# A change to a kernel

A Trainium2 kernel in Tile for eight cores. Each change is traced through the code before it is run; then its result is given, and at the end why.

## The inputs

From the reference program:

~~~python
D_MODEL = 1024
BATCH = 1
SEQ = 512
DEPTH = 1
CHUNK = 64
N_META = 16
LEAD_PAD = CHUNK - N_META
A_HEADS = 16
A_KV_HEADS = 4
A_GROUP = A_HEADS // A_KV_HEADS
A_HEAD_DIM = 64
WINDOW = 128
WINDOW_CHUNKS = WINDOW // CHUNK
G_HEADS = 8
G_DK = 128
G_DV = 128
CONV_K = 4
FFN_HIDDEN = -(-8 * D_MODEL // (3 * 256)) * 256
ALPHA = (2 * DEPTH) ** 0.25
BETA_INIT = (8 * DEPTH) ** -0.25
A_Q = A_HEADS * A_HEAD_DIM
A_KV = A_KV_HEADS * A_HEAD_DIM
G_QK = G_HEADS * G_DK
G_VW = G_HEADS * G_DV
SPLITS = (A_Q, A_KV, A_KV, G_QK, G_QK, G_VW, G_VW, G_HEADS, G_HEADS, D_MODEL, D_MODEL)
SPLIT_IDX = [int(i) for i in np.cumsum(SPLITS)[:-1]]
PROJ_WIDTH = int(sum(SPLITS))
CONV_CH = 2 * G_QK + G_VW
kernel_name = "hybrid_swa_sink_gdn_gated_merge_deepnorm"
_drawn_inputs = setup_float32
def setup_float32(seed: int = 0) -> dict:
    key = jax.random.key(0)
    ks = jax.random.split(key, 24)
    f32 = jnp.float32
    def nrm(k, shape, scale):
        return jax.random.normal(k, shape, f32) * scale
    dt = jnp.exp(jax.random.uniform(ks[9], (DEPTH, G_HEADS), f32, math.log(1e-3), math.log(1e-1)))
    return {
        'x': nrm(ks[0], (BATCH, SEQ, D_MODEL), 1.0),
        'meta': nrm(ks[1], (N_META, D_MODEL), 1.0),
        'ln_in_g': 1.0 + nrm(ks[2], (D_MODEL,), 0.02),
        'ln_in_b': nrm(ks[3], (D_MODEL,), 0.02),
        'w_in': nrm(ks[4], (DEPTH, D_MODEL, PROJ_WIDTH), D_MODEL ** -0.5),
        'b_in': nrm(ks[5], (DEPTH, PROJ_WIDTH), 0.02),
        'attn_sinks': nrm(ks[6], (DEPTH, A_HEADS), 1.0),
        'conv_w': nrm(ks[7], (DEPTH, CONV_K, CONV_CH), CONV_K ** -0.5),
        'a_log': jnp.log(jax.random.uniform(ks[8], (DEPTH, G_HEADS), f32, 1.0, 16.0)),
        'dt_bias': dt + jnp.log(-jnp.expm1(-dt)),
        'gdn_norm_g': 1.0 + nrm(ks[10], (DEPTH, G_DV), 0.02),
        'w_branch_a': nrm(ks[11], (DEPTH, A_Q, D_MODEL), BETA_INIT * A_Q ** -0.5),
        'w_branch_b': nrm(ks[12], (DEPTH, G_VW, D_MODEL), BETA_INIT * G_VW ** -0.5),
        'w_out': nrm(ks[13], (DEPTH, D_MODEL, D_MODEL), BETA_INIT * D_MODEL ** -0.5),
        'b_out': nrm(ks[14], (DEPTH, D_MODEL), 0.02),
        'ln1_g': 1.0 + nrm(ks[15], (DEPTH, D_MODEL), 0.02),
        'ln1_b': nrm(ks[16], (DEPTH, D_MODEL), 0.02),
        'w_ffn_in': nrm(ks[17], (DEPTH, D_MODEL, 2 * FFN_HIDDEN), D_MODEL ** -0.5),
        'w_ffn_out': nrm(ks[18], (DEPTH, FFN_HIDDEN, D_MODEL), BETA_INIT * FFN_HIDDEN ** -0.5),
        'ln2_g': 1.0 + nrm(ks[19], (DEPTH, D_MODEL), 0.02),
        'ln2_b': nrm(ks[20], (DEPTH, D_MODEL), 0.02),
    }
def setup_float32(seed=0):
    import zlib
    import numpy as np
    out = dict(_drawn_inputs(seed))
    spreads = {}
    factors = {'meta': 4.492,
     'ln_in_b': 2.799,
     'b_in': 8.0,
     'attn_sinks': 200.0,
     'gdn_norm_g': 27.684,
     'b_out': 3.285,
     'ln1_g': 2.746,
     'ln1_b': 2.758,
     'ln2_g': 22.744,
     'ln2_b': 23.696,
     'w_branch_a': 5.884}
    for name, (base, spread) in spreads.items():
        noise = np.random.default_rng([zlib.crc32(name.encode()), seed]).standard_normal(out[name].shape)
        drawn = base * np.exp(spread * noise) if base else spread * noise
        out[name] = __import__('jax').numpy.asarray(drawn.astype(out[name].dtype))
    for name, factor in factors.items():
        out[name] = (out[name] * factor).astype(out[name].dtype)
    return out
def setup_inputs():
    return {k: jnp.asarray(v).astype(jnp.bfloat16) for k, v in setup_float32(0).items()}
~~~

## The kernel

This version passes the check below. Parts that the changes do not touch are left out, as marked.

~~~python
from concourse import mybir
import concourse.bass as bass
BF = mybir.dt.bfloat16
F32 = mybir.dt.float32
AF = mybir.ActivationFunctionType
ALU = mybir.AluOpType
AX = mybir.AxisListType
GROUPS = [list(range(8))]
ALL = ("core_a", "core_b", "hbm")
ALPHA = 2.0 ** 0.25
NEG = -1.0e30
TAGS = {"w_k": ("w2k", 7), "w_v": ("w2k", 7), "w_q": ("w2k", 7), "w_aq": ("w2k", 7), "w_ga": ("w2k", 7), "w_gb": ("w2k", 7), "w_z": ("w2k", 7),
        "Y": ("Y", 4), "TT": ("TT", 4), "Tn": ("Tn", 2), "sg": ("sg", 2),
        "kTth": ("th", 2), "vTth": ("th", 2), "qTth": ("th", 2),
        "wakd": ("a2k", 3), "Qb": ("a2k", 3), "Pe": ("a2k", 3), "Pn": ("a2k", 3), "PT": ("a2k", 3),
        "tg": ("f2k", 2), "gb2": ("f2k", 2),
        "w_branch_a": ("w16k", 1), "part": ("w16k", 1), "tmpA": ("t1", 2), "t1": ("t1", 2)}
def input_shard_spec():
    return {"w_ffn_out": (None, ALL, None), "x": (None, ALL, None), "meta": (ALL, None), "attn_sinks": (None, ALL),
            "dt_bias": (None, ALL), "a_log": (None, ALL)}
# ... lines 21 to 30 stand in the diff
    def T(shape, dt=BF, name="t"):
        uid[0] += 1
        if name in TAGS:
            tag, n_ = TAGS[name]
            return sb.tile(shape, dt, name=f"{name}_{uid[0]}", tag=tag, bufs=n_)
        return sb.tile(shape, dt, name=f"{name}_{uid[0]}")
    def P(dt=F32, name="p", pool=None):
        uid[0] += 1
# ... lines 39 to 44 stand in the diff
        tc.add_manual_dep(inst.ins, on.ins.name, mybir.DependencyInfo(mybir.DependencyClass.Sync, mybir.DependencyReason.DATA), reason="hold")
# ... lines 46 to 56 stand in the diff
        dsts[f"fi{g}"] = fin[g][:]
    with tc.collective(replica_groups=GROUPS, shared_outs=list(dsts.values()), sems=len(dsts)) as cc:
        sem = dict(zip(dsts, cc.sems))
        def send(key, src, **pat):
            inc = cc.remote_dma_broadcast_einops(dsts[key], src, remote_sem=sem[key], **pat)
            cc.wait_inc(sem[key], inc, acquire=[dsts[key]])
# ... lines 63 to 65 left out
        rb = T([21, 128], name="rb")
        r1 = T([1, 256], name="r1")
        wz = T([128, 512], name="wz")
        V.memset(wz[:], 0.0)
        onesb = T([128, 128], BF, "onesb")
# ... lines 71 to 73 left out
        S.dma_start(out=xa[64:66, :], in_=ins["meta"][:, :])
        S.dma_start(out=rl[0:8, :], in_=ins["ln_in_g"].rearrange("(k p) -> k p", p=128))
        S.dma_start(out=rl[8:16, :], in_=ins["ln_in_b"].rearrange("(k p) -> k p", p=128))
        S.dma_start(out=r1[:, 66:67], in_=ins["dt_bias"][:, :])
        S.dma_start(out=r1[:, 67:68], in_=ins["a_log"][:, :])
        S.preload_act_table_set("natural_log_exp_and_others")
        ident = T([128, 128], BF, "ident")
        G.affine_select(ident[:], onesb[:], pattern=[[-1, 128]], compare_op=ALU.is_equal, fill=0.0, base=0, channel_multiplier=1)
        G.dma_start(out=ra[0:4, :], in_=b_in[0, 1536:1536 + 4096].rearrange("(k c) -> k c", c=1024)[:, bass.ds(pid * 128, 128)])
        G.dma_start(out=ra[4:16, :], in_=ins["conv_w"][0].rearrange("j (k c) -> j k c", c=1024)[:, :, bass.ds(pid * 128, 128)])
        G.dma_start(out=r1[:, 0:64], in_=b_in[0:1, bass.ds(kv * 64 + 1280, 64)])
# ... lines 85 to 88 left out
        def wload(col0, name):
            t_ = T([128, 8, 128], name=name)
            return t_, LD.dma_start(out=t_[:], in_=wsrc(pid * 128 + col0, 128))
        w_k, _ = wload(2560, "w_k")
        wv2 = T([128, 8, 66], name="wv2")
        LD.dma_start(out=wv2[:, :, 0:64], in_=wsrc(kv * 64 + 1280, 64))
        with nc.allow_non_contiguous_dma(reason="two columns"):
            for i_ in range(2):
                LD.dma_start(out=wv2[:, :, 64 + i_:65 + i_], in_=wsrc(pid + 5632 + 8 * i_, 1))
        eps5 = T([128, 1], F32, "eps5")
# ... lines 99 to 104 stand in the diff
        V.memset(negrow[:], NEG)
        bufs = {}
# ... lines 107 to 115 stand in the diff
        for hf in range(2):
            V.bn_stats(st[:, hf, :], xa[:, hf * 512:(hf + 1) * 512])
# ... lines 118 to 120 left out
        S.activation(lv[:, 0:1], mv[:, 1:2], AF.Ln, bias=eps5[0:66, :])
        S.activation(lv[:, 1:2], lv[:, 0:1], AF.Exp, scale=-0.5)
# ... lines 123 to 141 left out
        def hall(k):
            return H(k)[:, :, 0:64]
        def hmeta(k):
            return H(k)[:, :, 64:66]
        def htok(k, r_):
            return H(k)[:, r_, 0:64]
# ... lines 148 to 159 left out
        G.affine_select(NGi[:], zerob[:], pattern=[[1, 128]], compare_op=ALU.is_ge, fill=NEG, base=0, channel_multiplier=-1)
        def blockdiag(b, name):
            t_ = T([128, 128], BF, name)
            n = 128 // b
            G.affine_select(t_[:].rearrange("p (a b) -> p a b", b=b), onesb[:].rearrange("p (a b) -> p a b", b=b),
                            pattern=[[-b, n], [0, b]], compare_op=ALU.is_ge, fill=0.0, base=0, channel_multiplier=1)
            G.affine_select(t_[:].rearrange("p (a b) -> p a b", b=b), t_[:].rearrange("p (a b) -> p a b", b=b),
                            pattern=[[b, n], [0, b]], compare_op=ALU.is_ge, fill=0.0, base=b - 1, channel_multiplier=-1)
# ... lines 168 to 175 stand in the diff
        pair2, pair4 = T([128, 128], F32, "pair2"), T([128, 128], F32, "pair4")
        V.tensor_reduce(amod[:], ident[:].rearrange("p (r a) -> p a r", a=16), axis=AX.X, op=ALU.max)
# ... lines 178 to 180 left out
        V.tensor_reduce(am64[:], ident[:].rearrange("p (r a) -> p a r", a=64), axis=AX.X, op=ALU.max)
        V.tensor_scalar(pair2[:].rearrange("p (r a) -> p r a", a=64), am64[:].unsqueeze(1).to_broadcast([128, 2, 64]), 0.5, None, ALU.mult)
        V.tensor_reduce(am32[:], ident[:].rearrange("p (r a) -> p a r", a=32), axis=AX.X, op=ALU.max)
# ... lines 184 to 189 left out
        ca = T([128, 16], F32, "ca")
# ... lines 191 to 202 left out
        w_q, _ = wload(1536, "w_q")
        w_aq, _ = wload(0, "w_aq")
        w_ak = T([128, 8, 64], name="w_ak")
# ... lines 206 to 215 left out
        w_ga, _ = wload(5648, "w_ga")
        w_gb, _ = wload(6672, "w_gb")
        w_z, _ = wload(4608, "w_z")
        rw = T([1, 3, 1024], name="rw")
        for i_, n_ in enumerate(("b_out", "ln2_g", "ln2_b")):
# ... lines 221 to 227 left out
        Wa = wfull("w_branch_a")
# ... lines 229 to 240 left out
        def half(k, s):
            return H(k)[:, 4 * s:4 * s + 4, :]
        def proj_part(ps2, w, ks):
            r_ = None
            for s in range(2):
                for k in ks:
                    i_ = mm(ps2[s][:, 0:264], w[:, k, :], half(k, s), start=(k == 0), stop=(k == 7))
# ... lines 248 to 256 stand in the diff
                if t < 4:
                    for u in range(2):
                        mm(pavv[u * 64:(u + 1) * 64, t, :], htok(k, 2 * t + u), wv2[:, k, :], start=(k == 0), stop=False)
                else:
                    mm(pavv[:, t, :], hmr[:, k, :], wv2[:, k, :], start=(k == 0), stop=False)
            mm(pavv[:, t, 65:66], onesb[0:1, :], r1[:, 66:67], start=False, stop=False)
            mm(pavv[:, t, :], onesb[0:1, :], r1[:, 0:66], start=False, stop=True)
# ... lines 264 to 277 left out
        def evac_proj(n_, ps2, bcol, engs=(None, None)):
            b_ = bufs[n_]
            for s in range(2):
                src = ps2[s][:, 0:264].rearrange("p (r t) -> p r t", t=66)
                d_ = b_[:, 19 + 256 * s:19 + 256 * (s + 1)].rearrange("p (r t) -> p r t", t=64)
                m_ = b_[:, 3 + 8 * s:11 + 8 * s].rearrange("p (r t) -> p r t", t=2)
                if engs[s] is None:
                    V.tensor_scalar(d_, src[:, :, 0:64], bcol, None, ALU.add)
                    V.tensor_scalar(m_, src[:, :, 64:66], bcol, None, ALU.add)
                else:
                    S.activation(d_, src[:, :, 0:64], AF.Identity, bias=bcol)
                    S.activation(m_, src[:, :, 64:66], AF.Identity, bias=bcol)
        def conv(n_, jc, pool):
            c2 = [P(name="pc", pool=pool) for _ in range(2)]
            for s in range(2):
                for j in range(4):
                    mm(c2[s][:, 0:264], dg[:, j * 3 + jc, :], bufs[n_][:, 264 * s + j:264 * s + j + 264], start=(j == 0), stop=(j == 3))
            return c2
        def silu2(c2, name):
            th = T([128, 528], name=name + "th")
            o_ = T([128, 528], name=name)
            for s in range(2):
                c_ = slice(264 * s, 264 * s + 264)
                S.activation(th[:, c_], c2[s][:, 0:264], AF.Tanh, scale=0.5)
            for s in range(2):
                c_ = slice(264 * s, 264 * s + 264)
                V.scalar_tensor_tensor(o_[:, c_], th[:, c_], 1.0, c2[s][:, 0:264], ALU.add, ALU.mult)
            return o_
# ... lines 306 to 316 left out
        kT = silu2(ck, "kT")
# ... lines 318 to 327 left out
        def gbcast(mask, pool):
            p_ = P(name="pE", pool=pool)
# ... lines 330 to 336 left out
        eg = T([128, 3, 5], F32, "eg")
# ... lines 338 to 346 left out
        DmT = T([128, 4, 128], BF, "DmT")
# ... lines 348 to 351 left out
        def tl(a, t):
            return a[:, 16 + t * 128:16 + (t + 1) * 128]
# ... lines 354 to 370 left out
        for s in range(1, 2):
            for k in range(8):
                mm(pv2[s][:, 0:264], w_v[:, k, :], half(k, s), start=(k == 0), stop=(k == 7))
        cN, cV, cKb = sm[:, 10, :], sm[:, 11, :], sm[:, 12, :]
        V.scalar_tensor_tensor(cV, beta, 0.5, r[:], ALU.mult, ALU.mult)
        V.scalar_tensor_tensor(cN, cV, -2.0, r[:], ALU.mult, ALU.mult)
        V.tensor_tensor(cKb, cN, eg[:, 0, :], ALU.mult)
        sh = {}
        def bc4(c_):
# ... lines 380 to 506 stand in the diff
            nmx = T([128, 8], F32, "nmx")
            sme = T([128, 8], F32, "sme")
            def scores(gch):
                psc = PF(name="psc")
                for i, c in enumerate(gch):
                    lq = Qb[:, c, :, :].rearrange("p a b -> p (a b)")
                    o_ = i * 144
                    mm(psc[:, o_:o_ + 16], lq, akT[:, 0:16])
                    if c % 2:
                        mm(psc[:, o_ + 16:o_ + 144], lq, akT[:, 16 + (c - 1) * 64:16 + (c + 1) * 64])
                    else:
                        mm(psc[:, o_ + 16:o_ + 80], lq, akT[:, 16 + c * 64:16 + (c + 1) * 64])
                        if c == 0:
                            mm(psc[:, o_ + 80:o_ + 144], onesb[0:1, :], negrow[:])
                        else:
                            mm(psc[:, o_ + 80:o_ + 144], lq, akT[:, 16 + (c - 1) * 64:16 + c * 64])
                return psc
            def smax(gch, psc):
                n, g0 = len(gch), gch[0]
                V.tensor_reduce(mx[:, g0:g0 + n], psc[:, 0:n * 144].rearrange("p (n c) -> p n c", c=144), axis=AX.X, op=ALU.max)
                V.tensor_scalar(nmx[:, g0:g0 + n], mx[:, g0:g0 + n], snk[:], -1.0, ALU.max, ALU.mult)
# ... lines 528 to 549 stand in the diff
            Vmm = T([128, 8, 64], name="Vmm")
            cmask = bd[16][:].rearrange("p (c m) -> p c m", m=16)[:, :, 0]
            G.tensor_tensor(Vmm[:], Vmr[:].unsqueeze(1).to_broadcast([128, 8, 64]), cmask.unsqueeze(2).to_broadcast([128, 8, 64]), ALU.mult)
# ... lines 553 to 558 stand in the diff
            V.reciprocal(rden[:], den[:])
            Pn = T([128, 8, 128], name="Pn")
# ... lines 561 to 566 stand in the diff
            ppm = PF(BF, "ppm")
            PE.transpose(ppm[:, 0:128], Pm[:].rearrange("p a b -> p (a b)"), ident[:])
            yield
            PT = T([128, 8, 128], name="PT")
# ... lines 571 to 578 stand in the diff
                    o_ = pya[hh * 64:(hh + 1) * 64, c * 64:(c + 1) * 64]
# ... lines 580 to 601 stand in the diff
            return True
        def build_N(R, tiles, src, Dx):
            n = len(tiles)
            Nn = T([R, n, R], name="Nn")
            for i, t in enumerate(tiles):
                V.scalar_tensor_tensor(Nn[:, i, :], src[i], cN[0:R, t:t + 1], Dx[:, i, :], ALU.mult, ALU.mult)
            return Nn
        offm = {}
        def inverse(key, R, n, Nn, cp0, cp1, PP):
            I_ = ident[0:R, 0:R]
            W_ = n * R
            def bc(m_):
# ... lines 614 to 619 stand in the diff
            P1, P1T, A1T, NT = (T([R, n, R], name=x) for x in ("P1", "P1T", "A1T", "NT"))
            V.tensor_tensor(P1[:], Nn[:], bc(bd[8]), ALU.mult)
            yield
            V.tensor_tensor(P1T[:], v3(pt_), bc(bd[8]), ALU.mult)
            cps(NT[:], v3(pt_))
            V.tensor_tensor(A1T[:], P1T[:], bc(ident), ALU.add)
            offT = {}
            b = 8
            while b < R:
# ... lines 629 to 635 stand in the diff
                mm(pa[0:R, c], P1T[:, i, :], P1[:, i, :])
            yield
# ... lines 638 to 644 stand in the diff
                mm(pa[0:R, c], P2T[:, i, :], P2[:, i, :], start=False)
                mm(pb[0:R, c], I_, A1T[:, i, :], stop=False)
                mm(pb[0:R, c], P2[:, i, :], A1T[:, i, :], start=False)
            yield
            Y, TT = T([R, n, R], name="Y"), T([R, n, R], name="TT")
            cp0(Y[:], v3(pa))
            cp1(TT[:], v3(pb))
# ... lines 652 to 658 stand in the diff
                        mm(pa[0:R, c], TT[:, i, :], Y[:, i, :])
                    mm(pb[0:R, c], Y[:, i, :], TT[:, i, :])
                yield
                TT2 = T([R, n, R], name="TT")
                if not last:
                    Tn = T([R, n, R], name="Tn")
                    cp0(Tn[:], v3(pa))
                cp1(TT2[:], v3(pb))
# ... lines 667 to 670 left out
                pa = PP(name="pi")
# ... lines 672 to 679 left out
        inverse.out = {}
        for b in (8, 16, 32, 64):
            offm[b] = T([128, 128], BF, f"off{b}")
            G.tensor_tensor(offm[b][:], bd[2 * b][:], bd[b][:], ALU.subtract)
        fill(1)
        N0 = build_N(128, (0, 1), [pG[:, 0:128], pG[:, 128:256]], Dm[:, 0:2, :])
        g0 = inverse((128, 0), 128, 2, N0, cpv, cps, P)
        next(g0)
        N1 = build_N(128, (2, 3), [pG[:, 256:384], pG[:, 384:512]], Dm[:, 2:4, :])
        g1 = inverse((128, 1), 128, 2, N1, cps, cpv, P)
# ... lines 690 to 705 stand in the diff
        mm(pu[0:16, 0:128], TTm[:, 0, :], Vm[:])
        um = T([16, 128], name="um")
        S.copy(um[:], pu[0:16, 0:128])
        uw, ML, QT = {}, {}, {}
        pw = {}
        for t in range(4):
            pw[t] = P(name="puw")
            mm(pw[t][:, 0:256], TT2[t // 2][:, t % 2, :], VK[:, t, :])
# ... lines 714 to 720 left out
        for t in range(4):
            p2 = P(name="pml")
            if t < 3:
                mm(p2[:, 0:128], uw[t][:, 128:256], Kd[:, t, :])
            mm(p2[:, 128:256], qn[:, t, :], ident[:], stop=False)
            mm(p2[:, 128:256], uw[t][:, 128:256], AT[:, t, :], start=False)
            mq = T([128, 256], name="mq")
            if t < 3:
                (cpv if t % 2 else cps)(mq[:], p2[:, 0:256])
            else:
                cpv(mq[:, 128:256], p2[:, 128:256])
# ... lines 732 to 738 stand in the diff
        pos, frs = [], []
        def out_stats(t):
            S.activation(junk[:], pos[t][:, 0:128], AF.Square, accum_out=oss[:, t:t + 1])
            ve_ = T([128, 1], F32, "ve2")
            V.scalar_tensor_tensor(ve_[:], oss[:, t:t + 1], 1.0 / 128, eqc[:, t:t + 1], ALU.mult, ALU.add)
            fr = T([128, 1], F32, "fr")
# ... lines 745 to 751 stand in the diff
                mm(pS[:, 0:128], Kd[:, t, :], uw[t][:, 0:128], stop=False)
                mm(pS[:, 0:128], ML[t], St[:], start=False)
            po = P(name="po")
            mm(po[:, 0:128], AT[:, t, :], uw[t][:, 0:128], stop=False)
            mm(po[:, 0:128], QT[t], St[:], start=False)
            pos.append(po)
            if t < 3:
                S2 = T([128, 128], name="S")
                V.scalar_tensor_tensor(S2[:], St[:], eg[:, 2, t:t + 1], pS[:, 0:128], ALU.mult, ALU.add)
                St = S2
# ... lines 762 to 798 stand in the diff
            V.bn_aggr(e_[:, 0:2], st_[:])
# ... lines 800 to 805 stand in the diff
            rr = T([128, 3], F32, "rr")
            V.scalar_tensor_tensor(rr[:, 0:1], ms[:, 0:1], ms[:, 2:3], ms[:, 1:2], ALU.mult, ALU.add)
            if on_act:
                S.activation(rr[:, 1:2], rr[:, 0:1], AF.Ln)
                S.activation(rr[:, 2:3], rr[:, 1:2], AF.Exp, scale=-0.5)
            else:
                G.tensor_tensor(rr[:, 2:3], rr[:, 0:1], mhalf[:, 0:1], ALU.pow)
# ... lines 813 to 819 stand in the diff
        ph = P(BF, "ph")
        for j in range(4):
            PE.transpose(ph[:, j * 128:(j + 1) * 128], xn1[:, j * 128:(j + 1) * 128], ident[:])
        h1s = [T([128, 8, 32], name="h1s") for _ in range(2)]
        phv = ph[:, 0:512].rearrange("p (j h t) -> p h j t", j=4, h=2)
        for g in range(2):
            t1 = T([128, 8, 32], F32, "t1")
            V.tensor_tensor(t1[:].rearrange("p (h j) t -> p h j t", h=2), phv[:, :, :, g * 32:(g + 1) * 32],
                            cb[:, 5:13].rearrange("p (h j) -> p h j", h=2).unsqueeze(3).to_broadcast([128, 2, 4, 32]), ALU.mult)
            V.tensor_tensor(h1s[g][:], t1[:], cb[:, 13:21].unsqueeze(2).to_broadcast([128, 8, 32]), ALU.add)
            send(f"h1{g}", h1s[g][:].rearrange("p k t -> p (k t)"), repeat="R p f -> S p R f")
        pgb2 = PF(name="pgb2")
        for q in range(4):
            qs = slice(q * 32, (q + 1) * 32)
            for v_ in range(2):
# ... lines 835 to 840 stand in the diff
        def ffn_in(g, f):
            R = 128 if f < 2 else 96
            fs = slice(f * 128, f * 128 + R)
            hg = h1T[g][:].rearrange("p r (k i a) -> p k i r a", k=8, i=2)
            pgg, puu = P(name="pgg"), P(name="puu")
            for k in range(8):
                mm(pgg[0:R, 0:256], wfg[:, k, fs], hg[:, k], start=(k == 0), stop=(k == 7))
            sg = T([128, 256], F32, "sg")
            S.activation(sg[0:R, :], pgg[0:R, 0:256], AF.Silu)
            for k in range(8):
                mm(puu[0:R, 0:256], wfu[:, k, fs], hg[:, k], start=(k == 0), stop=(k == 7))
            V.tensor_tensor(act[g][0:R, f, :], puu[0:R, 0:256], sg[0:R, :], ALU.mult)
        def ffn_out(g):
            pf_ = {}
            for i in range(2):
                for hf in range(2):
                    p_ = PF(name="pf")
                    for f in range(3):
                        R = 128 if f < 2 else 96
# ... lines 860 to 878 left out
        def fin_norm(g, on_act):
            pfin = pfins[g]
            mean, rstd = ln_comb(pfin[:, 0:256], pair4, on_act, lambda m_: V.scalar_tensor_tensor(ys[g][:], pfin[:, 0:256], m_, gb2[:, 0:256], ALU.subtract, ALU.mult))
            yb_ = T([128, 256], BF, "yb_")
            V.scalar_tensor_tensor(yb_[:], ys[g][:], rstd, gb2[:, 256:512], ALU.mult, ALU.add)
            send(f"fi{g}", yb_[:], repeat="R p f -> S p R f")
        ys = [T([128, 256], F32, "y") for _ in range(2)]
        for f in range(3):
            ffn_in(0, f)
# ... lines 888 to 896 stand in the diff
        fin_res(1)
# ... lines 898 to 904 left out
~~~

## The check

Each version is built for the chip and then run in the instruction-level simulator with its race detector on. The run must end, and the outputs must be finite and agree with the reference within bounds. A version can fail by a data race, a semaphore race, a deadlock, NaN or inf, wrong values, a read of memory that it has not written, or a refusal by the build. The simulator fills memory that was never written with NaN and refuses most reads of bytes that still belong to an earlier tile. Tile gives a tile its slot at its first write; tiles of one tag take their slots in the order in which the code first writes them, while other ready work may be reordered; a deadlock over slots is found when the kernel is built.

## Change 1, to the kernel above

~~~diff
--- before.py
+++ after.py
@@ -21,10 +21,10 @@
 def kernel(tc, ins, outs):
     nc = tc.nc
     pid = nc.partition_id()
-    with tc.sbuf_pool(name="sb", bufs=1) as sb, tc.psum_pool(name="ps", bufs=5) as psm, \
-            tc.psum_pool(name="pf", bufs=3) as psf, tc.manual_schedule():
-        build(tc, nc, pid, ins, outs[0], sb, psm, psf)
-def build(tc, nc, pid, ins, out, sb, psm, psf):
+    with tc.sbuf_pool(name="sb", bufs=1) as sb, tc.psum_pool(name="ps", bufs=4) as psm, \
+            tc.psum_pool(name="pf", bufs=2) as psf, tc.psum_pool(name="pd", bufs=2) as psd, tc.manual_schedule():
+        build(tc, nc, pid, ins, outs[0], sb, psm, psf, psd)
+def build(tc, nc, pid, ins, out, sb, psm, psf, psd):
     w_in, b_in = ins["w_in"], ins["b_in"]
     V, S, G, PE, LD = nc.vector, nc.scalar, nc.gpsimd, nc.tensor, nc.sync
     uid = [0]
@@ -39,6 +39,8 @@
         return (pool or psm).tile([128, 512 if dt == F32 else 1024], dt, name=f"{name}_{uid[0]}", tag="bank")
     def PF(dt=F32, name="f"):
         return P(dt, name, psf)
+    def PD(dt=F32, name="d"):
+        return P(dt, name, psd)
     def mm(o, l, r, start=True, stop=True, **kw):
         return PE.matmul(o, l, r, start=start, stop=stop, **kw)
     def after(inst, on):
@@ -46,11 +48,11 @@
     cps = lambda o_, i_: S.copy(o_, i_)
     cpv = lambda o_, i_: V.tensor_copy(o_, i_)
     hA, hB = T([128, 8, 264], name="hA"), T([128, 8, 264], name="hB")
-    rcv, ybr = T([128, 8, 192], name="rcv"), T([128, 8, 64], name="ybr")
+    rya, rgt, ybr = T([128, 8, 64], name="rya"), T([128, 8, 128], name="rgt"), T([128, 8, 64], name="ybr")
     h1T = [T([128, 8, 256], name="h1T") for _ in range(2)]
     prc = [h[:].rearrange("p r f -> p (r f)")[:, 0:2048].rearrange("p (i c) -> p i c", i=2) for h in (hA, hB)]
     fin = h1T
-    dsts = {"hA": hA[:], "hB": hB[:], "rcv": rcv[:], "ybr": ybr[:]}
+    dsts = {"hA": hA[:], "hB": hB[:], "rya": rya[:], "rgt": rgt[:], "ybr": ybr[:]}
     for g in range(2):
         dsts[f"h1{g}"] = h1T[g][:]
         dsts[f"pr{g}"] = prc[g].rearrange("p i c -> p (i c)")
@@ -99,6 +101,8 @@
         V.memset(eps5[:], 1e-5)
         mhalf = T([128, 16], F32, "mhalf")
         V.memset(mhalf[:], -0.5)
+        mhalf2, mtmp = T([128, 16], F32, "mhalf2"), T([128, 16], F32, "mtmp")
+        V.memset(mhalf2[:], 2.0)
         zerob = T([128, 128], BF, "zerob")
         V.memset(zerob[:], 0.0)
         negrow = T([1, 64], BF, "negrow")
@@ -107,9 +111,12 @@
         for n_ in "kvq":
             bufs[n_] = T([128, 531], name="cb" + n_)
             V.memset(bufs[n_][:, 0:3], 0.0)
-        warm = PF(name="warm")
-        for i in range(11):
-            mm(warm[:], wz[:, 0:128], wz[:])
+        warm = PD(name="warm")
+        def spin(n, w=512):
+            for _ in range(n):
+                mm(warm[:, 0:w], wz[:, 0:128], wz[:, 0:w])
+        spin(11)
+        spin(16, 128)
         pl = P(BF, "pl")
         PE.transpose(pl[:, 0:16], rl[:], ident[0:16, 0:16])
         st = T([66, 2, 6], F32, "st")
@@ -168,8 +175,8 @@
             return t_
         bd = {b: blockdiag(b, f"bd{b}") for b in (8, 16, 32, 64)}
         bd[128] = onesb
-        for i in range(9):
-            mm(warm[:], wz[:, 0:128], wz[:])
+        G.tensor_tensor(mtmp[:], mhalf2[:], mhalf[:], ALU.pow)
+        spin(12)
         amod = T([128, 16], BF, "amod")
         sel = T([128, 2, 32], BF, "sel")
         am64, am32 = T([128, 64], F32, "am64"), T([128, 32], F32, "am32")
@@ -248,9 +255,9 @@
                     r_ = r_ or i_
             return r_
         pk2 = [P(name="pk") for _ in range(2)]
-        pv2 = [P(name="pv") for _ in range(2)]
+        pv2 = [PD(name="pv") for _ in range(2)]
         proj_part(pk2, w_k, range(4))
-        pav = P(name="pav")
+        pav = PF(name="pav")
         pavv = pav[:, 0:330].rearrange("p (t c) -> p t c", c=66)
         for t in range(5):
             for k in range(8):
@@ -380,127 +387,101 @@
             return c_.unsqueeze(2).to_broadcast([128, 4, 128])
         def r4(p_):
             return p_[:, 0:512].rearrange("p (t c) -> p t c", t=4)
-        snd = T([128, 8, 3, 64], name="snd")
-        def filler():
-            evac_proj("v", pv2, ca[:, 2:3], (1, None))
+        sya = T([128, 8, 64], name="sya")
+        sgt = T([128, 8, 2, 64], name="sgt")
+        def dense():
+            for n_ in ("aq", "ak", "q", "z", "ga", "gb"):
+                while not {"aq": "v", "ak": "v", "q": "ak", "z": "q", "ga": "q", "gb": "z"}[n_] in done:
+                    yield
+                if n_ == "q":
+                    p2 = [PD(name="pq") for _ in range(2)]
+                    for s in range(2):
+                        for k in range(8):
+                            mm(p2[s][:, 0:264], w_q[:, k, :], half(k, s), start=(k == 0), stop=(k == 7))
+                            if k % 4 == 3:
+                                yield
+                    sh["q"] = p2
+                    continue
+                p_ = PD(name="p" + n_)
+                if n_ == "ak":
+                    wakd = T([128, 8, 128], name="wakd")
+                    G.tensor_copy(wakd[:].rearrange("p k (r c) -> p k r c", r=2), w_ak[:].unsqueeze(2).to_broadcast([128, 8, 2, 64]))
+                w = {"aq": w_aq, "ak": None, "z": w_z, "ga": w_ga, "gb": w_gb}[n_]
+                w = wakd if w is None else w
+                for k in range(8):
+                    mm(p_[:], w[:, k, :], hall(k), start=(k == 0), stop=(k == 7))
+                    if k % 2:
+                        yield
+                if n_ == "ak":
+                    pakm = P(name="pakm")
+                    for k in range(8):
+                        mm(pakm[:, 0:16], wakd[:, k, :], hmeta(k), start=(k == 0), stop=(k == 7))
+                    mm(pakm[:, 16:18], onesb[0:1, :], r1[:, 68:70])
+                    akT = T([128, 528], name="akT")
+                    cb = sh["cb"]
+                    V.tensor_scalar(akT[:, 0:16], pakm[:, 0:16], cb[:, 3:4], None, ALU.add)
+                    snk = T([128, 1], F32, "snk")
+                    for hh in range(2):
+                        V.tensor_copy(snk[hh * 64:(hh + 1) * 64, :], pakm[hh * 64:(hh + 1) * 64, 16 + hh:17 + hh])
+                    sh["akT"], sh["snk"] = akT, snk
+                sh[n_] = p_
+        done = set()
+        dgen = dense()
+        def need(n_):
+            while n_ not in sh:
+                next(dgen, None)
+            return sh[n_]
+        def chain():
+            evac_proj("v", pv2, ca[:, 2:3], (1, 1))
+            done.add("v")
+            pb_ = PF(BF, "pb")
+            PE.transpose(pb_[:, 0:21], rb[:], ident[0:21, 0:21])
+            yield
+            sh["cb"] = cb = T([128, 21], F32, "cb")
+            V.tensor_copy(cb[:], pb_[:, 0:21])
             pET = gbcast(NGi, psf)
             yield
+            hb = T([128, 8], F32, "hb")
+            V.tensor_scalar(hb[:, 0:2], cb[:, 0:2], 0.5, None, ALU.mult)
+            V.tensor_scalar(hb[:, 2:3], cb[:, 2:3], 0.125, None, ALU.mult)
+            V.tensor_scalar(hb[:, 3:4], ca[:, 3:4], 0.5, None, ALU.mult)
+            V.tensor_scalar(hb[:, 4:5], cb[:, 4:5], 0.5, None, ALU.mult)
+            V.tensor_tensor(hb[:, 5:6], hb[:, 4:5], ca[:, 3:4], ALU.mult)
             for t in range(4):
                 S.activation(DmT[:, t, :], pET[:, t * 128:(t + 1) * 128], AF.Exp, bias=gcol[:, 1, t:t + 1])
             cv = conv("v", 2, psf)
             yield
             vT = silu2(cv, "vT")
-            q2 = [PF(name="pq") for _ in range(2)]
-            for s in range(2):
-                for k in range(8):
-                    mm(q2[s][:, 0:264], w_q[:, k, :], half(k, s), start=(k == 0), stop=(k == 7))
-                yield
-            evac_proj("q", q2, ca[:, 0:1], (1, None))
-            pb_ = PF(BF, "pb")
-            PE.transpose(pb_[:, 0:21], rb[:], ident[0:21, 0:21])
-            cb = T([128, 21], F32, "cb")
-            cps(cb[:], pb_[:, 0:21])
-            sh["cb"] = cb
-            yield
-            cq = conv("q", 0, psf)
-            yield
-            sh["qT"] = qT = silu2(cq, "qT")
+            yield
             p_ = PF(BF, "nk")
             for t in range(4):
                 PE.transpose(p_[:, t * 128:(t + 1) * 128], tl(kT, t), ident[:])
             PE.transpose(p_[0:16, 512:640], kT[:, 0:16], ident[:])
-            yield
-            sh["VK"] = VK = T([128, 4, 256], name="VK")
-            sh["Kd"] = Kd = T([128, 4, 128], name="Kd")
-            V.tensor_tensor(VK[:, :, 128:256], r4(p_), bc4(cKb[:, 0:4]), ALU.mult)
-            sh["Kdm"] = Kdm = T([16, 128], name="Kdm")
-            V.tensor_scalar(Kdm[:], p_[0:16, 512:640], eg[0:16, 1, 4:5], None, ALU.mult)
-            for t in range(4):
-                S.activation(Kd[:, t, :], p_[:, t * 128:(t + 1) * 128], AF.Copy, scale=eg[:, 1, t:t + 1])
-            p_ = PF(BF, "nv")
-            for t in range(4):
-                PE.transpose(p_[:, t * 128:(t + 1) * 128], tl(vT, t), ident[:])
-            PE.transpose(p_[0:16, 512:640], vT[:, 0:16], ident[:])
-            yield
-            V.tensor_tensor(VK[:, :, 0:128], r4(p_), bc4(cV[:, 0:4]), ALU.mult)
-            sh["Vm"] = Vm = T([16, 128], name="Vm")
-            V.tensor_scalar(Vm[:], p_[0:16, 512:640], cV[0:16, 4:5], None, ALU.mult)
-            p_ = PF(BF, "nq")
-            for t in range(4):
-                PE.transpose(p_[:, t * 128:(t + 1) * 128], tl(qT, t), ident[:])
-            pAT = PF(name="pAT")
-            for t in range(4):
-                mm(pAT[:, t * 128:(t + 1) * 128], tl(kT, t), tl(qT, t))
-            sqq = T([128, 512], name="sqq")
-            S.activation(sqq[:], qT[:, 16:528], AF.Square)
-            yield
-            sh["qn"] = qn = T([128, 4, 128], name="qn")
-            V.tensor_tensor(qn[:], r4(p_), bc4(eg[:, 0, 0:4]), ALU.mult)
-            sh["AT"] = AT = T([128, 4, 128], name="AT")
-            V.tensor_tensor(AT[:], r4(pAT), DmT[:], ALU.mult)
-            pz = PF(name="pz")
-            for t in range(4):
-                for k in range(8):
-                    for u in range(2):
-                        mm(pz[u * 64:(u + 1) * 64, t * 128:(t + 1) * 128], htok(k, 2 * t + u), w_z[:, k, :], start=(k == 0), stop=False)
-                mm(pz[:, t * 128:(t + 1) * 128], onesb[0:1, :], r1[:, 128:256], start=False)
-                if t == 1:
-                    yield
-            yield
-            tz = T([128, 512], name="tz")
-            S.activation(tz[:], pz[:], AF.Tanh, scale=0.5)
-            zs = T([128, 512], name="zs")
-            V.scalar_tensor_tensor(zs[:], tz[:], 1.0, pz[:], ALU.add, ALU.mult)
-            sh["zs"] = zs
-            pqq = PF(name="pqq")
-            for t in range(4):
-                mm(pqq[:, t:t + 1], sqq[:, t * 128:(t + 1) * 128], onesb[:, 0:1])
-            yield
-            eqc = T([128, 4], F32, "eqc")
-            V.tensor_scalar(eqc[:], pqq[:, 0:4], 4e-6, 1.28e-4, ALU.add, ALU.mult)
-            sh["eqc"] = eqc
-            paq = PF(name="paq")
-            for k in range(4):
-                mm(paq[:], w_aq[:, k, :], hall(k), start=(k == 0), stop=False)
-            wakd = T([128, 8, 128], name="wakd")
-            G.tensor_copy(wakd[:].rearrange("p k (r c) -> p k r c", r=2), w_ak[:].unsqueeze(2).to_broadcast([128, 8, 2, 64]))
-            yield
-            for k in range(4, 8):
-                mm(paq[:], w_aq[:, k, :], hall(k), start=False, stop=(k == 7))
-            hb = T([128, 8], F32, "hb")
-            V.tensor_scalar(hb[:, 0:2], cb[:, 0:2], 0.5, None, ALU.mult)
-            V.tensor_scalar(hb[:, 2:3], cb[:, 2:3], 0.125, None, ALU.mult)
-            yield
+            paq = need("aq")
             Qb = T([128, 8, 2, 64], name="Qb")
             G.memset(Qb[:].rearrange("p a b c -> p (a b c)"), 0.0)
             for hh in range(2):
                 sl = slice(hh * 64, (hh + 1) * 64)
                 S.activation(Qb[sl, :, hh, :], paq[sl, :].rearrange("p (c q) -> p c q", q=64), AF.Identity, bias=hb[sl, 2:3], scale=0.125)
-            pak = PF(name="pak")
-            for k in range(4):
-                mm(pak[:], wakd[:, k, :], hall(k), start=(k == 0), stop=False)
-            yield
-            for k in range(4, 8):
-                mm(pak[:], wakd[:, k, :], hall(k), start=False, stop=(k == 7))
-            pakm = PF(name="pakm")
-            for k in range(8):
-                mm(pakm[:, 0:16], wakd[:, k, :], hmeta(k), start=(k == 0), stop=(k == 7))
-            mm(pakm[:, 16:18], onesb[0:1, :], r1[:, 68:70])
-            yield
-            akT = T([128, 528], name="akT")
+            yield
+            sh["VK"] = VK = T([128, 4, 256], name="VK")
+            sh["Kd"] = Kd = T([128, 4, 128], name="Kd")
+            V.tensor_tensor(VK[:, :, 128:256], r4(p_), bc4(cKb[:, 0:4]), ALU.mult)
+            V.tensor_tensor(Kd[:], r4(p_), bc4(eg[:, 1, 0:4]), ALU.mult)
+            sh["Kdm"] = Kdm = T([16, 128], name="Kdm")
+            V.tensor_scalar(Kdm[:], p_[0:16, 512:640], eg[0:16, 1, 4:5], None, ALU.mult)
+            p_ = PF(BF, "nv")
+            for t in range(4):
+                PE.transpose(p_[:, t * 128:(t + 1) * 128], tl(vT, t), ident[:])
+            PE.transpose(p_[0:16, 512:640], vT[:, 0:16], ident[:])
+            yield
+            V.tensor_tensor(VK[:, :, 0:128], r4(p_), bc4(cV[:, 0:4]), ALU.mult)
+            sh["Vm"] = Vm = T([16, 128], name="Vm")
+            V.tensor_scalar(Vm[:], p_[0:16, 512:640], cV[0:16, 4:5], None, ALU.mult)
+            pak = need("ak")
+            akT, snk = sh["akT"], sh["snk"]
             S.activation(akT[:, 16:528], pak[:], AF.Identity, bias=cb[:, 3:4])
-            V.tensor_scalar(akT[:, 0:16], pakm[:, 0:16], cb[:, 3:4], None, ALU.add)
-            snk = T([128, 1], F32, "snk")
-            for hh in range(2):
-                V.tensor_copy(snk[hh * 64:(hh + 1) * 64, :], pakm[hh * 64:(hh + 1) * 64, 16 + hh:17 + hh])
-            pga = PF(name="pga")
-            for k in range(4):
-                mm(pga[:], w_ga[:, k, :], hall(k), start=(k == 0), stop=False)
-            yield
-            for k in range(4, 8):
-                mm(pga[:], w_ga[:, k, :], hall(k), start=False, stop=(k == 7))
-            tg = [T([128, 512], F32, "tg") for _ in range(2)]
-            S.activation(tg[0][:], pga[:], AF.Tanh, bias=hb[:, 0:1], scale=0.5)
+            done.add("ak")
             yield
             Pe = T([128, 8, 144], name="Pe")
             mx = T([128, 8], F32, "mx")
@@ -528,22 +509,17 @@
                 for i, c in enumerate(gch):
                     S.activation(Pe[:, c, :], psc[:, i * 144:(i + 1) * 144], AF.Exp, bias=nmx[:, c:c + 1], accum_out=sme[:, c:c + 1])
             s0 = scores((0, 1, 2))
-            V.tensor_scalar(snd[:, :, 0, :], tg[0][:].rearrange("p (s c) -> p s c", c=64), 0.5 / ALPHA, 0.5 / ALPHA, ALU.mult, ALU.add)
-            pgb = PF(name="pgb")
-            for k in range(4):
-                mm(pgb[:], w_gb[:, k, :], hall(k), start=(k == 0), stop=False)
             yield
             smax((0, 1, 2), s0)
             s1 = scores((3, 4, 5))
-            for k in range(4, 8):
-                mm(pgb[:], w_gb[:, k, :], hall(k), start=False, stop=(k == 7))
-            yield
-            S.activation(tg[1][:], pgb[:], AF.Tanh, bias=hb[:, 1:2], scale=0.5)
+            yield
             smax((3, 4, 5), s1)
             s2 = scores((6, 7))
             yield
             smax((6, 7), s2)
-            V.tensor_scalar(snd[:, :, 1, :], tg[1][:].rearrange("p (s c) -> p s c", c=64), 0.5 / ALPHA, 0.5 / ALPHA, ALU.mult, ALU.add)
+            q2 = need("q")
+            evac_proj("q", q2, ca[:, 0:1], (None, 1))
+            done.add("q")
             G.memset(Vw[64:128, 1, 0, :], 0.0)
             G.tensor_copy(Vw[0:64, 1, :, :], Vw[0:64, 0, :, :])
             G.tensor_copy(Vw[64:128, 1, 1:4, :], Vw[64:128, 0, 0:3, :])
@@ -553,6 +529,7 @@
             yield
             es = T([128, 8], F32, "es")
             S.activation(es[:], nmx[:], AF.Exp, bias=snk[:])
+            cq = conv("q", 0, psf)
             den = T([128, 8], F32, "den")
             V.tensor_tensor(den[:], es[:], sme[:], ALU.add)
             rden = T([128, 8], F32, "rden")
@@ -561,6 +538,24 @@
             V.tensor_tensor(Pn[:], Pe[:, :, 16:144], rden[:].unsqueeze(2).to_broadcast([128, 8, 128]), ALU.mult)
             Pm = T([128, 8, 16], name="Pm")
             V.tensor_tensor(Pm[:], Pe[:, :, 0:16], rden[:].unsqueeze(2).to_broadcast([128, 8, 16]), ALU.mult)
+            yield
+            sh["qT"] = qT = silu2(cq, "qT")
+            yield
+            p_ = PF(BF, "nq")
+            for t in range(4):
+                PE.transpose(p_[:, t * 128:(t + 1) * 128], tl(qT, t), ident[:])
+            pAT = PF(name="pAT")
+            for t in range(4):
+                mm(pAT[:, t * 128:(t + 1) * 128], tl(kT, t), tl(qT, t))
+            sqq = T([128, 512], name="sqq")
+            S.activation(sqq[:], qT[:, 16:528], AF.Square)
+            yield
+            qn = T([128, 4, 128], name="qn")
+            V.tensor_tensor(qn[:], r4(p_), bc4(eg[:, 0, 0:4]), ALU.mult)
+            AT = T([128, 4, 128], name="AT")
+            V.tensor_tensor(AT[:], r4(pAT), DmT[:], ALU.mult)
+            sh["qn"], sh["AT"] = qn, AT
+            yield
             ppt = PF(BF, "ppt")
             for c in range(8):
                 PE.transpose(ppt[:, c * 128:(c + 1) * 128], Pn[:, c, :], ident[:])
@@ -571,8 +566,13 @@
             cpv(PT[:, 0:4, :].rearrange("p a b -> p (a b)"), ppt[:, 0:512])
             cps(PT[:, 4:8, :].rearrange("p a b -> p (a b)"), ppt[:, 512:1024])
             PmT = T([128, 128], name="PmT")
-            cps(PmT[:], ppm[:, 0:128])
-            yield
+            cpv(PmT[:], ppm[:, 0:128])
+            pqq = PF(name="pqq")
+            for t in range(4):
+                mm(pqq[:, t:t + 1], sqq[:, t * 128:(t + 1) * 128], onesb[:, 0:1])
+            yield
+            sh["eqc"] = eqc = T([128, 4], F32, "eqc")
+            V.tensor_scalar(eqc[:], pqq[:, 0:4], 4e-6, 1.28e-4, ALU.add, ALU.mult)
             pya = PF(name="pya")
             for c in range(8):
                 for hh in range(2):
@@ -580,22 +580,36 @@
                     mm(o_, Vw[:, 1 - c % 2, c // 2, :], PT[:, c, hh * 64:(hh + 1) * 64], stop=False)
                     mm(o_, Vmm[:, c, :], PmT[:, hh * 64:(hh + 1) * 64], start=False)
             yield
-            S.copy(snd[:, :, 2, :], pya[:].rearrange("p (s c) -> p s c", c=64))
-            send("rcv", snd[:].rearrange("p s a c -> p s (a c)"), rearrange="R p S f -> S p R f")
-            yield
-            yield
-            yield
+            S.copy(sya[:], pya[:].rearrange("p (s c) -> p s c", c=64))
+            send("rya", sya[:], rearrange="R p S f -> S p R f")
+            pz = need("z")
+            tz = T([128, 512], name="tz")
+            S.activation(tz[:], pz[:], AF.Tanh, bias=hb[:, 3:4], scale=0.5)
+            zb = T([128, 512], name="zb")
+            S.activation(zb[:], pz[:], AF.Identity, bias=hb[:, 5:6], scale=hb[:, 4:5])
+            zs = T([128, 512], name="zs")
+            V.scalar_tensor_tensor(zs[:], tz[:], 1.0, zb[:], ALU.add, ALU.mult)
+            done.add("z")
+            sh["zs"] = zs
+            yield
+            for gi, n_ in enumerate(("ga", "gb")):
+                p_ = need(n_)
+                tg = T([128, 512], F32, "tg")
+                S.activation(tg[:], p_[:], AF.Tanh, bias=hb[:, gi:gi + 1], scale=0.5)
+                V.tensor_scalar(sgt[:, :, gi, :], tg[:].rearrange("p (s c) -> p s c", c=64), 0.5 / ALPHA, 0.5 / ALPHA, ALU.mult, ALU.add)
+                yield
+            send("rgt", sgt[:].rearrange("p s a c -> p s (a c)"), rearrange="R p S f -> S p R f")
             pba = PF(name="pba")
             for ct in range(8):
                 for k in range(8):
-                    mm(pba[:, ct * 64:(ct + 1) * 64], Wa[:, k, ct * 128:(ct + 1) * 128], rcv[:, k, 128:192], start=(k == 0), stop=(k == 7))
-                if ct % 2 and ct < 7:
+                    mm(pba[:, ct * 64:(ct + 1) * 64], Wa[:, k, ct * 128:(ct + 1) * 128], rya[:, k, :], start=(k == 0), stop=(k == 7))
+                if ct % 2:
                     yield
-            sh["ma"] = ma = T([128, 8, 64], name="ma")
-            V.tensor_tensor(ma[:], pba[:].rearrange("p (a c) -> p a c", c=64), rcv[:, :, 0:64], ALU.mult)
-            yield
-        gen = filler()
-        def fill(n=1):
+            sh["pba"] = pba
+        gen = chain()
+        def fill(n=1, d=0):
+            for _ in range(d):
+                next(dgen, None)
             for _ in range(n):
                 if next(gen, "end") == "end":
                     return False
@@ -614,6 +628,9 @@
                 return m_[0:R, 0:R].unsqueeze(1).to_broadcast([R, n, R])
             def v3(p_):
                 return p_[0:R, 0:W_].rearrange("p (n c) -> p n c", n=n)
+            def two():
+                p_ = PP(name="pi")
+                return p_[:, 0:256], p_[:, 256:512]
             pt_ = PP(BF, "pNt")
             for i in range(n):
                 PE.transpose(pt_[0:R, i * R:(i + 1) * R], Nn[:, i, :], I_)
@@ -629,7 +646,7 @@
                 offT[b] = T([R, n, R], name=f"offT{b}")
                 G.tensor_tensor(offT[b][:], NT[:], bc(offm[b]), ALU.mult)
                 b *= 2
-            pa, pb = PP(name="pi"), PP(name="pi")
+            pa, pb = two()
             for i in range(n):
                 c = slice(i * R, (i + 1) * R)
                 mm(pb[0:R, c], P1[:, i, :], P1T[:, i, :])
@@ -638,7 +655,7 @@
             P2, P2T = T([R, n, R], name="P2"), T([R, n, R], name="P2T")
             cp0(P2[:], v3(pa))
             cp1(P2T[:], v3(pb))
-            pa, pb = PP(name="pi"), PP(name="pi")
+            pa, pb = two()
             for i in range(n):
                 c = slice(i * R, (i + 1) * R)
                 mm(pa[0:R, c], I_, I_, stop=False)
@@ -652,7 +669,7 @@
             b = 8
             while True:
                 last = b >= R
-                pa, pb = PP(name="pi"), PP(name="pi")
+                pa, pb = two()
                 for i in range(n):
                     c = slice(i * R, (i + 1) * R)
                     if not last:
@@ -690,16 +707,18 @@
         next(g1)
         NM = build_N(16, (4,), [Gm[:]], Dmm[:].unsqueeze(1))
         live = [g0, g1]
-        gm = inverse((16, 0), 16, 1, NM, cpv, cpv, PF)
+        gm = inverse((16, 0), 16, 1, NM, cpv, cpv, P)
         step = 0
         while live:
-            fill(1)
+            fill(1, 2)
             for g_ in list(live):
                 if next(g_, "end") == "end":
                     live.remove(g_)
             next(gm, None)
         while next(gm, "end") != "end":
-            fill(1)
+            pass
+        while "AT" not in sh:
+            fill(1, 1)
         TTm, TT2 = inverse.out[(16, 0)], [inverse.out[(128, i)] for i in range(2)]
         VK, Kd, Kdm, Vm, qn, AT = (sh[x] for x in ("VK", "Kd", "Kdm", "Vm", "qn", "AT"))
         pu = P(name="pum")
@@ -732,7 +751,7 @@
             ML[t], QT[t] = mq[:, 0:128], mq[:, 128:256]
         while "eqc" not in sh:
             fill(1)
-        zs, eqc, cb = sh["zs"], sh["eqc"], sh["cb"]
+        eqc, cb = sh["eqc"], sh["cb"]
         ybn = T([128, 4, 128], name="ybn")
         oss = T([128, 4], F32, "oss")
         junk = T([128, 128], F32, "junk")
@@ -745,7 +764,7 @@
             G.tensor_tensor(fr[:], ve_[:], mhalf[:, 0:1], ALU.pow)
             frs.append(fr)
         def out_norm(t):
-            V.scalar_tensor_tensor(ybn[:, t, :], pos[t][:, 0:128], frs[t][:], zs[:, t * 128:(t + 1) * 128], ALU.mult, ALU.mult)
+            V.tensor_scalar(ybn[:, t, :], pos[t][:, 0:128], frs[t][:], None, ALU.mult)
         for t in range(4):
             if t < 3:
                 pS = P(name="pS")
@@ -762,37 +781,40 @@
             out_stats(t)
             if t > 0:
                 out_norm(t - 1)
-            fill(1)
+            fill(1, 1)
         out_norm(3)
         pyb = P(BF, "pyb")
         for t in range(4):
             PE.transpose(pyb[:, t * 128:(t + 1) * 128], ybn[:, t, :], ident[:])
         ybs = T([128, 8, 64], name="ybs")
-        V.tensor_scalar(ybs[:].rearrange("p s c -> p (s c)"), pyb[:, 0:512], cb[:, 4:5], 0.5, ALU.mult, ALU.mult)
+        while "zs" not in sh:
+            fill(1)
+        V.tensor_tensor(ybs[:].rearrange("p s c -> p (s c)"), pyb[:, 0:512], sh["zs"][:], ALU.mult)
+        V.tensor_scalar(rw[:, 0, :], rw[:, 0, :], 1.0 / ALPHA, None, ALU.mult)
         send("ybr", ybs[:], rearrange="R p S f -> S p R f")
         while fill(1):
             pass
         S.preload_act_table_set("natural_log_exp_and_others")
-        V.tensor_scalar(rw[:, 0, :], rw[:, 0, :], 1.0 / ALPHA, None, ALU.mult)
         pmx = P(name="pmx")
         for hf in range(2):
             rr_ = slice(hf * 64, (hf + 1) * 64)
             mm(pmx[rr_, :], onesb[0:1, 0:64], rw[:, 0, hf * 512:(hf + 1) * 512], stop=False)
             for j in range(4):
                 mm(pmx[rr_, j * 128:(j + 1) * 128], hs[hf][:, j, 0:64], ident[:], start=False, stop=False)
-        ma = sh["ma"]
+        ma = T([128, 8, 64], name="ma")
+        V.tensor_tensor(ma[:], sh["pba"][:].rearrange("p (a c) -> p a c", c=64), rgt[:, :, 0:64], ALU.mult)
         pbb = P(name="pbb")
         mg = T([128, 8, 64], name="mg")
         mb = T([128, 8, 64], name="mb")
         for ct in range(8):
             for k in range(8):
                 mm(pbb[:, ct * 64:(ct + 1) * 64], Wb[:, k, ct * 128:(ct + 1) * 128], ybr[:, k, :], start=(k == 0), stop=(k == 7))
-        V.tensor_tensor(mb[:], pbb[:].rearrange("p (a c) -> p a c", c=64), rcv[:, :, 64:128], ALU.mult)
+        V.tensor_tensor(mb[:], pbb[:].rearrange("p (a c) -> p a c", c=64), rgt[:, :, 64:128], ALU.mult)
         V.tensor_tensor(mg[:], mb[:], ma[:], ALU.add)
         for k in range(8):
             for hf in range(2):
                 mm(pmx[hf * 64:(hf + 1) * 64, :], mg[:, k, :], Wo[:, k, hf * 512:(hf + 1) * 512], start=False, stop=(k == 7))
-        def ln_comb(src, pairm, on_act=True, between=None):
+        def ln_comb(src, pairm, on_act=True, between=None, spins=0):
             st_ = T([128, 6], F32, "sth")
             V.bn_stats(st_[:], src)
             e_ = T([128, 3], F32, "e")
@@ -800,6 +822,8 @@
             V.tensor_scalar(e_[:, 2:3], e_[:, 0:1], -1.0, None, ALU.mult)
             V.scalar_tensor_tensor(e_[:, 1:2], e_[:, 0:1], e_[:, 0:1], e_[:, 1:2], ALU.mult, ALU.add)
             pm_ = P(name="pmh")
+            if spins:
+                spin(spins, 128)
             mm(pm_[:, 0:3], pairm[:], e_[:])
             ms = T([128, 3], F32, "ms")
             V.tensor_tensor(ms[:], pm_[:, 0:3], eps3[:], ALU.add)
@@ -813,7 +837,9 @@
             if between is not None:
                 between(ms[:, 0:1])
             return ms[:, 0:1], rr[:, 2:3]
-        mean, rstd = ln_comb(pmx[:], pair2)
+        warm = PD(name="warm2")
+        mean, rstd = ln_comb(pmx[:], pair2, spins=14)
+        spin(20, 128)
         S.preload_act_table_set("silu_and_others")
         xn1 = T([128, 512], BF, "xn1")
         V.tensor_scalar(xn1[:], pmx[:], mean, rstd, ALU.subtract, ALU.mult)
@@ -835,6 +861,7 @@
                 mm(pgb2[qs, v_ * 256:(v_ + 1) * 256], onesb[0:1, 0:32], rw[:, 1 + v_, q * 256:(q + 1) * 256], tile_position=(0, q * 32))
         gb2 = T([128, 512], F32, "gb2")
         cps(gb2[:], pgb2[:])
+        spin(28, 128)
         act = [T([128, 3, 256], name="act") for _ in range(2)]
         part_ = T([128, 2, 2, 1024], name="part")
         part = [part_[:, g] for g in range(2)]
@@ -888,9 +915,9 @@
         ffn_in(1, 0)
         ffn_out(0)
         ffn_in(1, 1)
+        ffn_in(1, 2)
         fin_res(0)
         fin_sum(0)
-        ffn_in(1, 2)
         fin_norm(0, False)
         ffn_out(1)
         S.preload_act_table_set("natural_log_exp_and_others")
~~~

### Trace

1. The hunks in order.
- Pools: `ps` goes from 5 to 4 banks and `pf` from 3 to 2; `pd` is new with 2. `PD` is added.
- `rcv` [128,8,192] becomes `rya` [128,8,64] and `rgt` [128,8,128], each with its own key and semaphore.
- `mhalf2` and `mtmp` are new. `warm` moves to PD under `spin`.
- `pv2` moves to PD and `pav` to PF.
- `filler` splits into `dense` (projections into PD) and `chain` (the rest, PF), tied by `done`, `sh` and `need`. z is computed transposed.
- `inverse` puts `pa` and `pb` in one bank through `two()`, and `gm` uses P.
- Three of the driver loops call `fill(1, 2)` or `fill(1, 1)`. `ybn` loses the z factor and `ybs` gains it. `ma` moves out of the generator.
- `warm2` and further spins are added; `ffn_in(1, 2)` moves up.

2. Banks in total: 4 + 2 + 2 = 8, one 2 KiB bank per tile. The Trainium skill's PSUM page gives 8 banks per partition, so the pools fit exactly. SBUF: 1024 + 2048 bytes replace 3072 for both the receive and the send buffers; `zb` adds 1024 bytes and the two small tiles 64 each before padding. Growth is small.

3. Does `two()` break accumulation? The PSUM page says a start matmul clears the written bits of the whole bank in the quadrants it writes. For R=128, n=2, `pa` is columns 0..255 and `pb` 256..511. The risky group is the second: `mm(pa[0:R, c], I_, I_, stop=False)`, then `mm(pa[0:R, c], P2T..., start=False)`, then the `pb` pair. Each start is followed at once by its own accumulation, and PSUM writes land in issue order. At i=0 the `pb` start clears bits of a `pa` slice already complete, and data survives. At i=1 the same holds. The other groups using `two()` are single matmuls. The sums stay right.

4. `cp0` on VectorE and `cp1` on ScalarE now read one bank. Unordered, that is a collision even for two reads. Both are views of one tile, however, and same-bank accesses by two engines within a tensor are serialized by Tile. No unordered pair arises.

5. PD slots by hand. `warm` is written by `spin(11)`, `spin(16, 128)` and `spin(12)`, then is dead. `pv2[0]` and `pv2[1]` follow, one taking the warm slot once its matmuls end. `evac_proj("v", pv2, ca[:, 2:3], (1, 1))` reads both before `done.add("v")`. Then aq and ak take the two slots. q needs two slots and waits for "ak" in `done`; by then `Qb` has read `paq` and `akT` has read `pak`. z and ga take q's slots after `evac_proj("q", ...)`. gb waits for "z", added after `tz` and `zb` read `pz`. `warm2` follows `tg`'s reads. Every new first write has its release emitted earlier in the code, so no cycle.

6. Can `need` spin for ever while building? `need("aq")` runs with "v" in `done`; `need("ak")` has the same gate; `need("q")` follows `done.add("ak")`; `need("z")` follows `done.add("q")`; ga comes behind z, and gb runs after `done.add("z")`. Each gate is open before its call.

7. Could `dense` read `sh["cb"]` too early? The printed `fill(1)` before `N0` runs chain's first step. The first loop trip advances `dense` twice, only to k=3 of aq, and then chain sets `sh["cb"]`. The ak branch reads it trips later. An extra plain `fill` in left-out lines would only move chain further ahead. Ordered.

8. PF with two banks. `pb` is read before `pET`; `pET` is read by the four Exp activations before `conv("v", 2, psf)` takes both. `silu2` reads those before "nk"; nk's readers come before "nv". `s0` and `s1` alternate with `smax` before each new score tile. `conv("q")` takes both banks after `smax((6, 7), s2)`. nq with pAT, ppt with ppm, pqq, pya and pba follow in the same way; ppt and ppm are copied before `pqq`. In `ffn_out` four "pf" tiles go through the pool; the lines that empty them are left out, so whether each is drained before the third cannot be shown. It was already four tiles through three banks, which itself requires draining one of them before the fourth.

9. P with four banks. Each of `g0`, `g1` and `gm` empties its bank before writing its next; `pakm` makes at most four. `pu` is copied to `um` before the four `pw` tiles. In the recurrence `pS`, `po(t)` and `po(t-1)` are live: three. `pos[t-1]` is released by `out_norm(t - 1)`. Enough, on the printed lines.

10. SBUF tags. `a2k` has 3 slots for wakd, Qb, Pe, Pn, PT. Pn needs wakd or Qb free: wakd's last reader is the `pakm` matmul, Qb's the last `scores`, both emitted earlier. `f2k` has 2 slots: the two `tg`, then `gb2` after their reads. `w16k`: `part` comes after the last `Wa` matmul. These close.

11. The z algebra. `ra[0:4]` loads biases for columns 1536, 2560, 3584, 4608, so `ca[:, 3:4]` is taken as z's bias (its copy is left out; columns 0 and 2 serve q and v likewise). `tz` = tanh(0.5·pz + 0.5·b). `zb` = 0.5·g·pz + 0.5·g·b, with g in `cb[:, 4:5]`, as the old `ybs` line used it. `pz` is [dv, token] from `w_z[:, k, :]` against `hall(k)`, matching the layout of transposed `pyb`. The product equals the former 0.5·g·y·(1+tanh)·z. One PSUM input in `ybs`, SBUF `zs`: legal.

12. Transfers. Slot 0 of `sgt` is ga and slot 1 gb; `rgt[:, :, 0:64]` feeds `ma` and 64:128 feeds `mb`. `pba` reads `rya` after its send's `wait_inc(..., acquire=...)`. `dsts` has 11 keys and as many semaphores, one per key. Remote `pr` writes land in `hA`/`hB`: does a core still read there? Its z, ga and gb projections all feed `mg`, then `pmx`, then the h1 sends, and partial sums need every core's h1. Ordered by data.

13. Operands and spins. GpSimd pow on fp32 SBUF has initialised inputs; `wakd` copying is SBUF only. ScalarE scale and bias pointers are one column each. `spin` sees the rebound `warm` when `ln_comb` calls it, since `warm = PD(name="warm2")` precedes. The warm banks are never read.

14. Moved lines: `rw[:, 0, :]` is scaled before `pmx` uses it. `ffn_in(1, 2)` needs only h1T[1] and the weights, and fi1 is not sent until later. No early read.

15. Weighing: no certain fault found. The riskiest new access is the shared bank of `pa` and `pb`, closed by the adjacent `start=False` lines and per-tile ordering. What remains is slot exhaustion in left-out lines with the smaller pools, which would be a deadlock. The forecast is a pass.

Verdict before the run: it passes the check (chance of passing: 77 in 100).

### Result

The version passed the check.

## Why change 1 passed

A near version deadlocked:

~~~text
concourse.bass_interp.DeadlockException: Deadlock detected!
Tile pi_183_833 (needed by I-835, InstMatmult from kernel.py::45) is waiting for a slot of tag 'bank' of pool 'pf' (bufs=2); all of that tag's slots are held by nk_172_800, pi_182_832.
If the tiles on a line above must be live at the same time, raise bufs= for their tag or give some of them another tag.
Core 0, ins I-837, InstMatmult from kernel.py::45 deadlocked waiting for instruction I-835, InstMatmult from kernel.py::45 to start in instruction I-837
Core 0, ins I-838, InstMatmult from kernel.py::45 deadlocked waiting for instruction I-837, InstMatmult from kernel.py::45 to start in instruction I-838
~~~

From that version to this one (the hunks that bear on the fault; 5 others are left out):

~~~diff
--- before.py
+++ after.py
@@ -412,5 +414,5 @@
                         yield
                 if n_ == "ak":
-                    pakm = PF(name="pakm")
+                    pakm = P(name="pakm")
                     for k in range(8):
                         mm(pakm[:, 0:16], wakd[:, k, :], hmeta(k), start=(k == 0), stop=(k == 7))
@@ -622,4 +629,7 @@
             def v3(p_):
                 return p_[0:R, 0:W_].rearrange("p (n c) -> p n c", n=n)
+            def two():
+                p_ = PP(name="pi")
+                return p_[:, 0:256], p_[:, 256:512]
             pt_ = PP(BF, "pNt")
             for i in range(n):
@@ -637,5 +647,5 @@
                 G.tensor_tensor(offT[b][:], NT[:], bc(offm[b]), ALU.mult)
                 b *= 2
-            pa, pb = PP(name="pi"), PP(name="pi")
+            pa, pb = two()
             for i in range(n):
                 c = slice(i * R, (i + 1) * R)
@@ -646,5 +656,5 @@
             cp0(P2[:], v3(pa))
             cp1(P2T[:], v3(pb))
-            pa, pb = PP(name="pi"), PP(name="pi")
+            pa, pb = two()
             for i in range(n):
                 c = slice(i * R, (i + 1) * R)
@@ -660,5 +670,5 @@
             while True:
                 last = b >= R
-                pa, pb = PP(name="pi"), PP(name="pi")
+                pa, pb = two()
                 for i in range(n):
                     c = slice(i * R, (i + 1) * R)
@@ -698,5 +708,5 @@
         NM = build_N(16, (4,), [Gm[:]], Dmm[:].unsqueeze(1))
         live = [g0, g1]
-        gm = inverse((16, 0), 16, 1, NM, cpv, cpv, PF)
+        gm = inverse((16, 0), 16, 1, NM, cpv, cpv, P)
         step = 0
         while live:
~~~

The easiest place to break was bank slots, since the change leaves `ps` with 4 banks and `pf` with 2. The chain generator keeps its "nk" tile in `pf` over a yield: after the transposes it takes `paq` and builds `Qb`, yields, and only then do the `VK`, `Kd` and `Kdm` instructions read "nk".

In between, the driver loop runs `next(gm, None)`. In the near version `gm` was built with `PF`, and each `pa, pb = PP(name="pi"), PP(name="pi")` could want two banks. With "nk" that makes three tiles for two slots. The message names exactly this: `pi_183_833` waits while `nk_172_800` and `pi_182_832` hold `pf`. `g0` and `g1` use `P`, so the `pi` tiles in `pf` are `gm`'s. The readers of "nk" are emitted later on VectorE. In the printed driver `fill(1, 2)` runs before the next `next(gm, None)`, so they come ahead of `gm`'s copies of this pair; by a count of the yields they stand behind the reads of `pakm`, whose matmuls queue on TensorE after the stuck one. The message does not print that half of the cycle.

Two changes prevent it. `inverse((16, 0), 16, 1, NM, cpv, cpv, P)` takes `gm` out of `pf`, and `two()` puts `pa` and `pb` in one bank. `g0`, `g1` and `gm` then hold one `ps` bank each, and `pakm = P(name="pakm")` can be the fourth. With separate tiles the three inverses could want six. The slot rule comes from the message, the counts from the code.

On a chip. No chip run of this version is shown, and a pass in the simulator leaves that open.

The trace in hindsight. The forecast was right. Step 9 decided it: each inverse empties its bank before its next, and with `pakm` that is four of four. Step 3 rightly closes the accumulation in the shared bank.

Step 4 is false in "`cp0` on VectorE and `cp1` on ScalarE": that holds for `g0` only; `g1` passes `cps, cpv`, and `gm` passes `cpv, cpv`. The ordering argument still stands.

Step 8 counts the chain's own tiles and never sets the life of "nk" across its yield against `gm`; step 1 only lists `gm`'s move to `P`. Step 15 therefore ranks the shared bank riskiest, where the near run points to slots.

Step 8 on `ffn_out`, step 9's inverse tail and step 11's copy into `ca` rested on left-out lines. The pass settles the open slot doubt for this build.

To carry over. When pools shrink and interleaved generators share them, count, at each yield, the tiles still awaiting a reader plus the most tiles that every other generator can hold in the same pool.
